# Two-layer trunk with a gated MLP, attention mixer and product-key experts

A Trainium2 kernel in Tile, and a series of changes to it. Each change is traced through the code, then its result is given.

Each of two layers runs `mixer` and then `peer`, while one `Stream` loads weight tiles in the order of `entries`, splits those of kinds "w" and "v" into high and low halves in the pools `wp` and `vp`, and hands these out through `get()`. The mixer projects the normalized input into a gated MLP branch and attention operands, and runs twelve attention units as a software pipeline of `s1`, `s2` and `s3` with side generators in between. The `peer` part computes key scores, picks the best candidates, builds gate tables in DRAM and mixes expert rows, densely for 384 tokens and by gathers for the other 128. Matmuls accumulate in PSUM pools, the Scalar and Vector engines copy results out, and the scheduler orders all accesses by data dependencies and by the slots of each tag.

## The inputs

The reference program's inputs, by name, type and shape:

~~~text
x: float32 [1, 512, 1024]
c: float32 [1, 1024]
ada_w: float32 [2, 1024, 6144]
ada_b: float32 [2, 6144]
norm1_g: float32 [2, 1024]
norm2_g: float32 [2, 1024]
w_in: float32 [2, 1024, 2560]
sgu_w: float32 [2, 8, 128, 128]
sgu_b: float32 [2, 8, 128]
out_norm_a: float32 [2, 512]
out_norm_b: float32 [2, 512]
w_out: float32 [2, 1024, 1024]
peer_wq: float32 [2, 1024, 1024]
peer_k1: float32 [2, 128, 64]
peer_k2: float32 [2, 128, 64]
peer_u: float32 [2, 16384, 1024]
peer_v: float32 [2, 16384, 1024]
final_g: float32 [1024]
~~~

## The kernel

This version passes the check below. Parts that the changes do not touch are left out, as marked.

~~~python
from collections import deque
from contextlib import ExitStack
import concourse.bass as bass
import concourse.tile as tile
from concourse import mybir
from concourse._compat import with_exitstack
from concourse.masks import make_identity
F32 = mybir.dt.float32
F32R = mybir.dt.float32r
F16 = mybir.dt.float16
BF16 = mybir.dt.bfloat16
U32 = mybir.dt.uint32
I32 = mybir.dt.int32
AF = mybir.ActivationFunctionType
ALU = mybir.AluOpType
AX = mybir.AxisListType
PSUM = bass.MemoryType.PSUM
DRAM = bass.MemoryType.DRAM
P = 128
L = 2
NC = 8
T = 512
H = 8
NK = 128
EPS = 1e-6
PRE = 60
RAW1 = 5
RAW2 = 3
GAB = 3
AHEAD = 5
SDELAY = 4.0
SEND = 0.0
HP = 50
LAG2, LAG3 = 1, 1
RCUT = 2
TAIL = 2
SIDES = [["p1"], ["g0", "p2"], ["p3", "g1"], ["g2", "g3"]]
ADA_AFTER = [[0, 4, 0, 4, 0, 4, 2, 2, 2] + [2] * 4 + [2] * 8 + [2, 3] * 4, [0] * 2 + [2] * 6 + [1] * 20]
TD = 384
GSC = 8192.0
NEG = -3.0e38
ROWS = [16, 8, 5, 4, 3, 2, 2, 2] + [1] * 8
STARTS = [sum(ROWS[:i]) for i in range(16)]
NCAND = sum(ROWS)
class Stream:
    def __init__(self, tc, raw, part, entries, dma_ahead, prep_ahead, start=None):
        self.tc, self.nc = tc, tc.nc
        self.raw, self.part = deque(raw), part
        self.src, self.loaded, self.ready, self.plain = deque(entries), deque(), deque(), deque()
        self.da, self.pa = dma_ahead, prep_ahead
        self.start, self.held, self.preps = start, RAW1 if start else 0, 3 if start else 0
    def _load(self):
        kind, ap = self.src.popleft()
        r = self.raw[0].tile([P, 1024], F32, tag="raw", name="raw")
        self.raw.rotate(-1)
        r = r[:, : ap.shape[-1]]
        if self.held:
            self.held -= 1
            self.start("dma", self.nc.gpsimd.dma_start(r, ap))
        else:
            self.nc.sync.dma_start(r, ap)
        if kind == "a":
            self.plain.append(r)
        else:
            self.loaded.append((kind, r))
    def _prep(self):
        kind, r = self.loaded.popleft()
        pool = self.part[kind]
        hi = pool.tile([P, 1024], F32R, tag=f"{kind}hi", name=f"{kind}hi")
        lo = pool.tile([P, 1024], F32R, tag=f"{kind}lo", name=f"{kind}lo")
# ... lines 71 to 80 left out
    def fill(self):
        while True:
            if self.loaded and len(self.ready) < self.pa and self.loaded[0][0] in self.part:
                self._prep()
            elif self.src and len(self.loaded) + len(self.plain) < self.da:
                self._load()
            else:
                return
    def get_plain(self):
        while not self.plain:
            self._load()
        r = self.plain.popleft()
        self.fill()
        return r
    def get(self):
        if not self.ready:
            while not self.loaded:
                self._load()
            self._prep()
        t = self.ready.popleft()
        self.fill()
        return t
@with_exitstack
def tile_trunk(ctx, tc, a, dbg=None):
    nc = tc.nc
    V, S, G, PE = nc.vector, nc.scalar, nc.gpsimd, nc.tensor
    table = [None]
    def table_set(name):
        table[0] = tc.keep_in_program_order(S.preload_act_table_set(name)).ins.name
    LN_EXP = "natural_log_exp_and_others"
# ... lines 111 to 125 left out
    def act(out, in_, func, **kw):
        i = S.activation(out, in_, func, **kw)
        tc.add_manual_dep(i.ins, table[0], mybir.DependencyInfo(mybir.DependencyClass.NoSync, mybir.DependencyReason.DATA), reason="table set")
        return i
    def after(i, name):
        tc.add_manual_dep(i.ins, name, mybir.DependencyInfo(mybir.DependencyClass.NoSync, mybir.DependencyReason.DATA), reason="order")
    def dump(name, t):
        if dbg is not None and name in dbg:
            nc.sync.dma_start(dbg[name], t)
    const = ctx.enter_context(tc.tile_pool(name="const", bufs=1))
    keep = ctx.enter_context(tc.tile_pool(name="keep", bufs=1))
    rawp = ctx.enter_context(tc.tile_pool(name="rawp", bufs=RAW1))
    wp = ctx.enter_context(tc.tile_pool(name="wp", bufs=3))
    dram = ctx.enter_context(tc.tile_pool(name="dram", bufs=1, space=DRAM))
    ones = const.tile([P, P], F32, name="ones")
    G.memset(ones, 1.0)
    negones = const.tile([P, P], F32, name="negones")
    G.memset(negones, -1.0)
    negtri = const.tile([P, P], F32, name="negtri")
    G.affine_select(out=negtri, in_=negones, pattern=[[-1, P]], compare_op=ALU.is_ge, fill=0.0, base=0, channel_multiplier=1)
    negones_r = const.tile([P, P], F32R, name="negones_r")
    S.activation(negones_r, negones, AF.Copy)
    negtri_r = const.tile([P, P], F32R, name="negtri_r")
    S.activation(negtri_r, negtri, AF.Copy)
    blk = const.tile([P, P], F32, name="blk")
# ... lines 151 to 153 left out
    eps = const.tile([P, 1], F32, name="eps")
    G.memset(eps, EPS)
    ident = const.tile([P, P], F16, name="ident")
    make_identity(nc, ident)
    ident32 = const.tile([P, P], F32, name="ident32")
    make_identity(nc, ident32)
    identb = const.tile([P, P], BF16, name="identb")
    make_identity(nc, identb)
    hide = const.tile([P, P], BF16, name="hide")
    G.memset(hide, -1.0e30)
    G.affine_select(out=hide, in_=hide, pattern=[[-1, P]], compare_op=ALU.is_ge, fill=0.0, base=0, channel_multiplier=1)
    ioT = const.tile([P, NK, 2], F16, name="ioT")
    G.iota(ioT, pattern=[[1, NK], [0, 2]], base=0, channel_multiplier=0, allow_small_or_imprecise_dtypes=True)
    xT = keep.tile([P, NC, T], F32, name="xT")
    gv = keep.tile([P, 5, NC], F32, name="gv")
    nc.gpsimd.dma_start(gv, a["gv"])
    ong = keep.tile([P, L, NC], F32, name="ong")
    nc.gpsimd.dma_start(ong, a["ong"])
    adab = keep.tile([P, L, 48], F32, name="adab")
    nc.gpsimd.dma_start(adab, a["ada_b"])
    ca = keep.tile([P, NC], F32, name="ca")
    nc.sync.dma_start(ca, a["cT"])
    t1 = keep.tile([P, NC], F32, name="t1")
# ... lines 177 to 181 left out
    mod = [keep.tile([P, 48], F32, name=f"mod{l}") for l in range(L)]
    svec = [keep.tile([P, 2, NC], F32, name=f"svec{l}") for l in range(L)]
    hhi = keep.tile([P, NC, T], F32R, name="hhi")
    hlo = keep.tile([P, NC, T], F32R, name="hlo")
    hhi32 = hhi.bitcast(F32)
    SECTIONS = [
# ... lines 188 to 190 left out
    row_kept = dram.tile([P, 1024], F32, name="row_kept")
    class Ada:
        def __init__(self, l, tiles, pool, tmp, psum, tag):
            self.todo, self.tiles, self.behind = deque(SECTIONS[l]), tiles, None
            self.row = pool.tile([P, 1024], F32, name="row")
            self.junk = pool.tile([P, 1024], BF16, name="junkm")
# ... lines 197 to 199 left out
            for e in range(2):
                d = tmp.tile([P, 4, P], F32, tag="sq", name="diag", bufs=4)
                V.tensor_tensor(d, ident32.unsqueeze(1).to_broadcast([P, 4, P]), ca[:, 4 * e : 4 * e + 4].unsqueeze(2).to_broadcast([P, 4, P]), op=ALU.mult)
                ps = psum.tile([P, T], F32, tag=tag, name="rowps")
# ... lines 204 to 206 left out
        def tile(self):
            if not self.todo:
                return
            l, s, c = self.todo.popleft()
            col = s * 8 + c
            i = V.scalar_tensor_tensor(self.junk, self.tiles(), 1.0, self.row, ALU.mult, ALU.mult, accum_out=mod[l][:, col : col + 1])
            if self.behind is not None:
                after(i, self.behind)
            if l == 0 and s < 2:
                if s == 1 and c % 2 == 1:
                    self.finish(l, 0, c - 1, 2)
                    self.finish(l, 1, c - 1, 2)
            elif c == NC - 1:
                self.finish(l, s, 0, NC)
        def finish(self, l, s, c, n):
            q = slice(s * 8 + c, s * 8 + c + n)
            V.tensor_add(mod[l][:, q], mod[l][:, q], adab[:, l, q])
            if s in (1, 4):
                k = s // 3
                V.scalar_tensor_tensor(svec[l][:, k, c : c + n], mod[l][:, q], 1.0, gv[:, 2 * k + l, c : c + n], ALU.add, ALU.mult)
    def run(gen):
        for _ in gen:
            pass
    rstd = keep.tile([P, T], F32, name="rstd")
    tails = {}
    class Rms:
        def __init__(self, tmp, psum, tag, sq_tag=None, pairs=3):
            self.pairs = pairs
            self.kw = dict(tag=sq_tag) if sq_tag else dict(tag="sq", bufs=4)
            self.tmp, self.ps, self.n, self.sq = tmp, psum.tile([P, T], F32, tag=tag, name="ssq"), 0, None
        def step(self, c):
            sq = self.tmp.tile([P, T], F32, name="sq", **self.kw)
            square = S.activation(sq, xT[:, c, :], AF.Square).ins.name
            if self.sq is None and self.n < self.pairs:
                self.sq = sq
                return square
            if self.sq is not None:
                V.tensor_add(sq, sq, self.sq)
            PE.matmul(self.ps, ones, sq, start=(self.n == 0), stop=(c == NC - 1))
            self.sq, self.n = None, self.n + 1
            if c == NC - 1:
                m, t = (self.tmp.tile([P, T], F32, name="sq", **self.kw) for _ in range(2))
                rsqrt(rstd, self.ps, 1024.0, m, t, RCUT)
            return square
    def modulated(l, k, tmp, chunks=range(NC)):
        for c in chunks:
            h = tmp.tile([P, T], F32, tag="sq", name="hpre", bufs=4)
            V.scalar_tensor_tensor(h, xT[:, c, :], svec[l][:, k, c : c + 1], rstd, ALU.mult, ALU.mult)
            sh = mod[l][:, 24 * k + c : 24 * k + c + 1]
            j = S.activation(hhi[:, c, :], h, AF.Identity, bias=sh)
            i = V.scalar_tensor_tensor(hlo[:, c, :], h, sh, hhi32[:, c, :], ALU.add, ALU.subtract)
            if c == chunks[0]:
                tails["dve2"], tails["act2"] = i.ins.name, j.ins.name
    def mm3(ps, w, c, m, first, last, n=T):
        sl = slice(c * P, (c + 1) * P)
        PE.matmul(ps, w[0][:, sl], hhi[:, m, :n], start=first, stop=False)
        PE.matmul(ps, w[0][:, sl], hlo[:, m, :n], start=False, stop=False)
        PE.matmul(ps, w[1][:, sl], hhi[:, m, :n], start=False, stop=last)
    def mixer(l, ws):
        with ExitStack() as st:
            mx = st.enter_context(tc.tile_pool(name="mx", bufs=1))
            tmp = st.enter_context(tc.tile_pool(name="mxt", bufs=2))
            pj = st.enter_context(tc.tile_pool(name="pj", bufs=3, space=PSUM))
            pz = st.enter_context(tc.tile_pool(name="pz", bufs=2, space=PSUM))
            py = st.enter_context(tc.tile_pool(name="py", bufs=1, space=PSUM))
# ... lines 272 to 276 left out
            def wget():
                t = ws.get()
                for _ in range(ADA_AFTER[l][gets[0]]):
                    ad.tile()
                gets[0] += 1
                return t
            wT = mx.tile([P, 8, P], F32, name="wT")
            nc.gpsimd.dma_start(wT, a["sgu_w"][l])
            G.affine_select(out=wT, in_=wT, pattern=[[0, 8], [1, P]], compare_op=ALU.is_ge, fill=0.0, base=0, channel_multiplier=-1)
            bT = mx.tile([P, 4, P], F32, name="bT")
            nc.gpsimd.dma_start(bT, a["sgu_b"][l])
            va = mx.tile([P, 4, T], F32, name="va")
            vb = mx.tile([P, 4, T], F32, name="vb")
            uT = mx.tile([P, 4, T], F32, name="uT")
            qT, kT = [None] * 4, [None] * 4
            yb = mx.tile([P, 4, T], F32, name="yb")
            y = [uT[:, c, :] for c in range(4)] + [yb[:, c, :] for c in range(4)]
            def natural(dst, func):
                ps = [pj.tile([P, T], F32, tag="pj", name="pnat") for _ in range(3)] + [py.tile([P, T], F32, tag="y", name="pnat")]
                for pr in range(4):
                    w = wget()
                    for cc in range(2):
                        c = 2 * pr + cc
                        ww = slice(cc * T, (cc + 1) * T)
                        for tb in range(4):
                            tt = slice(tb * P, (tb + 1) * P)
                            PE.matmul(ps[tb], hhi[:, c, tt], w[0][:, ww], start=(c == 0), stop=False)
                            PE.matmul(ps[tb], hhi[:, c, tt], w[1][:, ww], start=False, stop=False)
                            PE.matmul(ps[tb], hlo[:, c, tt], w[0][:, ww], start=False, stop=(c == 7))
                            if tb % 2 == 1:
                                yield
                for tb in range(4):
                    S.activation(dst[:, tb, :], ps[tb], func)
            def block(dst, func, scale=1.0):
                w = wget()
                ps = pj.tile([P, T], F32, tag="pj", name="pblk")
                for c in range(NC):
                    mm3(ps, w, c, c, c == 0, c == NC - 1)
                    if c % 2 == 1:
                        yield
                S.activation(dst, ps, func, scale=scale)
            def front():
# ... lines 319 to 323 left out
                for _ in range(4):
                    ad.tile()
                pn = [pj.tile([P, T], F32, tag="pj", name="pnat") for _ in range(3)] + [py.tile([P, T], F32, tag="y", name="pnat")]
                pu = [pz.tile([P, 2, T], F32, tag="z", name="pu") for _ in range(2)]
# ... lines 328 to 348 left out
            if l == 0:
                front()
            else:
                run(natural(va, AF.Gelu_apprx_tanh))
            for tb in range(4):
                v3 = va[:, tb, :].rearrange("p (g d) -> p g d", g=8)
                mu = tmp.tile([P, 8], F32, tag="mu", name="mu")
# ... lines 356 to 358 left out
                sq = tmp.tile([P, T], F32, tag="sq", name="sqv", bufs=4)
                S.activation(sq, va[:, tb, :], AF.Square)
                if tb == 0:
                    vs = mx.tile([P, 4, 8], F32, name="vs")
                V.tensor_reduce(vs[:, tb, :], sq.rearrange("p (g d) -> p g d", g=8), axis=AX.X, op=ALU.add)
            for j in range(3 if l == 0 else 0, 4):
                run(block(uT[:, j, :], AF.Gelu_apprx_tanh))
            table_set(LN_EXP)
            rs, m, t = (mx.tile([P, 4, 8], F32, name=f"rs{k}") for k in range(3))
# ... lines 368 to 374 left out
            def group_rms(c):
                sq = tmp.tile([P, T], F32, tag="sq", name="sqg", bufs=4)
                V.tensor_mul(sq, y[c], y[c])
                ps = pj.tile([P, T], F32, tag="pj", name="gss")
                PE.matmul(ps, blk, sq, start=True, stop=True)
                r = tmp.tile([P, T], F32, tag="gr", name="gr")
                m, t = (tmp.tile([P, T], F32, tag="sq", name="sqg", bufs=4) for _ in range(2))
                rsqrt(r, ps, 64.0, m, t)
                V.scalar_tensor_tensor(y[c], y[c], ong[:, l, c : c + 1], r, ALU.mult, ALU.mult)
            def split_y(c):
                S.activation(hhi[:, c, :], y[c], AF.Copy)
                V.tensor_sub(hlo[:, c, :], y[c], hhi32[:, c, :])
            run(natural(vb, AF.Copy))
            def gmlp(j):
                ps = pj.tile([P, T], F32, tag="pj", name="psg")
                for n in range(4):
                    for e in range(2):
                        g = 2 * j + e
                        PE.matmul(ps[64 * e : 64 * e + 64, n * P : (n + 1) * P], va[:, n, g * 64 : (g + 1) * 64], wT[:, g, :], start=True, stop=True)
                sg = tmp.tile([P, 4, P], F32, tag="sq", name="sg", bufs=4)
                V.tensor_tensor(sg, ps.rearrange("p (n t) -> p n t", n=4), bT[:, j : j + 1, :].to_broadcast([P, 4, P]), op=ALU.add)
                V.tensor_mul(y[j], y[j], sg.rearrange("p n t -> p (n t)"))
                yield
                group_rms(j)
                yield
            def qk(j):
                qT[j] = mx.tile([P, T], F32, tag="qT", name="qT", bufs=2)
                kT[j] = mx.tile([P, T], F32, tag="kT", name="kT", bufs=2)
                yield from block(qT[j], AF.Copy, 0.125)
                yield from block(kT[j], AF.Copy)
            run(qk(0))
            UN = [[(3, 0), (2, P)], [(1, 0)], [(0, 0)]]
            units = [(j, u) for j in range(4) for u in range(3)]
            state = {}
            ypair = [None] * 4
            NB = LAG2 + 3
            def head_rows(e):
                return slice(64 * e, 64 * e + 64)
            def s1(k):
                j, u = units[k]
                n = sum(T - P * i for i, _ in UN[u])
                z = pz.tile([P, 2, T], F32, tag="z", name="z")
                for i, o in UN[u]:
                    for e in range(2):
                        rows = head_rows(e)
                        PE.matmul(z[:, e, o : o + T - P * i], kT[j][rows, i * P : (i + 1) * P], qT[j][rows, i * P :], start=(o == 0), stop=False, skip_group_check=True)
                for i, o in UN[u]:
                    for e in range(2):
                        PE.matmul(z[:, e, o : o + P], identb, hide, start=False, stop=True, skip_group_check=True)
                pt = tmp.tile([P, 2, T], F32, tag="pt", name="pt", bufs=1)
                act(pt[:, :, :n], z[:, :, :n], AF.Abs)
                act(pt[:, :, :n], pt[:, :, :n], AF.Exp, scale=-1.0)
                act(pt[:, :, :n], pt[:, :, :n], AF.Ln, bias=1.0)
                V.scalar_tensor_tensor(pt[:, :, :n], z[:, :, :n], 0.0, pt[:, :, :n], ALU.max, ALU.add)
                w, bufs = (T, 1) if u == 2 else (T - P, 3)
                ph = tmp.tile([P, 2, w], F32R, tag=f"ph{w}", name="ph", bufs=bufs)
                pl = tmp.tile([P, 2, w], F32R, tag=f"pl{w}", name="pl", bufs=bufs)
                S.activation(ph[:, :, :n], pt[:, :, :n], AF.Copy)
                V.tensor_sub(pl[:, :, :n], pt[:, :, :n], ph.bitcast(F32)[:, :, :n])
                p3 = None
                if u == 0:
                    p3 = tmp.tile([P, 2, P], F32, tag="p3", name="p3", bufs=2)
                    V.tensor_copy(p3, pt[:, :, 0:P])
                state[k] = [z, n, p3, [ph, pl], None]
            def s2(k):
                j, u = units[k]
                z, n, _, parts, _ = state[k]
                for x in parts:
                    for e in range(2):
                        PE.matmul(z[:, e, :n], negtri_r, x[:, e, :n], start=False, stop=True, skip_group_check=True)
                for i, o in UN[u]:
                    w = T - P * i
                    for k2 in range(k - u, k + 1):
                        for i2, o2 in UN[units[k2][1]]:
                            if i2 <= i:
                                continue
                            w2 = T - P * i2
                            split = w2 > P
                            for x in state[k2][3] if split else [state[k2][2]]:
                                for e in range(2):
                                    PE.matmul(z[:, e, o + w - w2 : o + w], negones_r if split else negones, x[:, e, o2 : o2 + w2], start=False, stop=True, skip_group_check=True)
                at = tmp.tile([P, 2, T], F32, tag="at", name="at", bufs=2)
                act(at[:, :, :n], z[:, :, :n], AF.Exp)
                state[k][4] = at
            def s3(k):
                j, u = units[k]
                if u == 0:
                    ypair[j] = py.tile([P, T], F32, tag="y", name="ypair")
                for i, o in UN[u]:
                    for e in range(2):
                        h = 2 * j + e
                        PE.matmul(ypair[j][head_rows(e), i * P :], vb[:, i, h * 64 : (h + 1) * 64], state[k][4][:, e, o : o + T - P * i], start=(i == 3), stop=(i == 0), skip_group_check=True)
                if u == 2:
                    S.activation(y[4 + j], ypair[j], AF.Copy)
                    group_rms(4 + j)
                    for c in {2: (0, 1, 2, 4, 5, 6), 3: (3, 7)}.get(j, ()):
                        split_y(c)
            def side(j):
                for x in SIDES[j]:
                    yield from (gmlp if x[0] == "g" else qk)(int(x[1]))
            sides = [side(j) for j in range(4)]
            def out_head():
                pout = pz.tile([P, 2, T], F32, tag="z", name="pout")
                for d in range(2):
                    head.append((d, wget(), pout[:, d, :]))
                for c in (0, 1, 2, 4, 5, 6, 3):
                    for _, w, ps in head:
                        mm3(ps, w, c, c, c == 0, False)
                    yield
            head = []
            oh = out_head()
            N = len(units)
            for k in range(N + LAG2 + LAG3):
                if k < N:
                    if k % 3 == 0 and k:
                        run(sides[k // 3 - 1])
                    s1(k)
                elif k == N:
                    run(sides[3])
# ... lines 494 to 497 left out
                if k < N:
                    for _ in range(4):
                        next(sides[k // 3], None)
                else:
                    for _ in range(4):
                        next(oh, None)
            run(oh)
            rms = Rms(tmp, py, "y")
            def out_block(d, ps):
                V.scalar_tensor_tensor(xT[:, d, :], ps, mod[l][:, 16 + d : 17 + d], xT[:, d, :], ALU.mult, ALU.add)
                rms.step(d)
            for _, w, ps in head:
                mm3(ps, w, 7, 7, False, True)
            for d, _, ps in head:
                out_block(d, ps)
            for d in range(2, NC):
                w, ps = wget(), pj.tile([P, T], F32, tag="pj", name="pout")
                for c in range(NC):
                    mm3(ps, w, c, c, c == 0, c == 7)
                out_block(d, ps)
            ws.raw, ws.da = deque([rawp]), RAW1 - 1
            if l == 0:
                dump("x1", xT)
    PG, NG = list(range(PRE // 4)), list(range(PRE // 4, NK // 4))
    ORDER = []
    for i in range(NK // 4):
        k = sum(1 for b in ORDER[::4] if b >= PRE)
        g = NG[k] if k < min(len(NG), (i * len(NG)) // (NK // 4) + 1) else PG[i - k]
        ORDER += range(4 * g, 4 * g + 4)
    def peer(l, ws, part):
        gd = dram.tile([NK // 4, P, TD // 32, P], F32, name=f"gd{l}")
        sp = dram.tile([PRE, P, TD], F32, name=f"sp{l}")
        with ExitStack() as outer:
            rk = outer.enter_context(tc.tile_pool(name="rk", bufs=1))
            hs = rk.tile([P, 1024], F32, name="hs")
            eid = rk.tile([P, P], I32, name="eid")
            gs = rk.tile([P, P], F32, name="gs")
            with ExitStack() as st:
                route_phase(l, ws, st, gd, sp, hs, eid, gs)
            with ExitStack() as st:
                dense_phase(l, ws, part, st, gd, sp, hs, eid, gs)
        if l == 0:
            dump("x2", xT)
    def route_phase(l, ws, st, gd, sp, hs, eid, gs):
            r1 = st.enter_context(tc.tile_pool(name="r1", bufs=1))
            psA = st.enter_context(tc.tile_pool(name="psA", bufs=3, space=PSUM))
            tv = r1.tile([P, 4, 8, 2, 16], F32, name="tv")
            ti = r1.tile([P, 4, 8, 2, 16], U32, name="ti")
            kb = r1.tile([P, 256], F32, name="kb")
            G.memset(kb, 0.0)
            nc.gpsimd.dma_start(kb[0:64, 0:P], a["k1T"][l])
            nc.gpsimd.dma_start(kb[64:128, P:256], a["k2T"][l])
            prefilled = [0]
            def prefill():
                b = prefilled[0]
                prefilled[0] += 1
                w = ws.get()
                ps = psA.tile([P, T], F32, tag="A", name="pA")
                for c in range(NC):
                    mm3(ps[:, :TD], w, c, c, c == 0, c == NC - 1, TD)
                    yield
                ga = r1.tile([P, TD], F32, tag="ga", name="ga", bufs=GAB)
                S.activation(ga, ps[:, :TD], AF.Gelu_apprx_tanh)
                nc.scalar.dma_start(sp[b], ga)
            with ExitStack() as s1:
                tmp = s1.enter_context(tc.tile_pool(name="rt", bufs=2))
                psS = s1.enter_context(tc.tile_pool(name="psS", bufs=4, space=PSUM))
                modulated(l, 1, tmp)
                first = [(ws.get(), psA.tile([P, T], F32, tag="A", name="pq")) for _ in range(2)]
# ... lines 567 to 569 left out
                for h in range(H):
                    if h < 2:
                        ps = first[h][1]
                    else:
                        w = ws.get()
                        ps = psA.tile([P, T], F32, tag="A", name="pq")
                        for c in range(NC):
                            mm3(ps, w, c, c, c == 0, c == NC - 1)
                    qh = tmp.tile([P, T], F32, tag="qh", name="qh")
                    S.activation(qh, ps, AF.Copy)
                    for t2 in (1, 0):
                        sc = psS.tile([P, 2, 256], F32, tag="S", name="sc")
                        for j in range(2):
                            tb = 2 * t2 + j
                            PE.matmul(sc[:, j, :], qh[:, tb * P : (tb + 1) * P], kb, start=True, stop=True)
                        ss = tmp.tile([P, 4, P], F32, tag="ss", name="ss", bufs=4)
                        S.activation(ss, sc.rearrange("p a (b n) -> p (a b) n", b=2), AF.Copy)
                        for r in range(4):
                            tb, b = 2 * t2 + r // 2, r % 2
                            v, ix, row = tv[:, tb, h, b, :], ti[:, tb, h, b, :], ss[:, r, :]
                            V.max(v[:, 0:8], row)
                            V.max_index(ix[:, 0:8], v[:, 0:8], row)
                            V.match_replace(row, v[:, 0:8], row, NEG)
                            V.max(v[:, 8:16], row)
                            V.max_index(ix[:, 8:16], v[:, 8:16], row)
                    if h == 0:
                        for half in range(2):
                            ph = psS.tile([P, 4, P], F32, tag="S", name="ph")
                            for c in range(4):
                                m = 4 * half + c
                                PE.matmul(ph[:, c, :], hhi32[:, m, TD:], ident32, start=True, stop=False)
                                PE.matmul(ph[:, c, :], hlo.bitcast(F32)[:, m, TD:], ident32, start=False, stop=True)
                            S.activation(hs[:, half * T : (half + 1) * T], ph, AF.Copy)
                    if h % 2 == 1:
                        run(prefill())
            if l == 0:
                dump("tv", tv)
                dump("ti", ti)
            with ExitStack() as s2:
                cs = s2.enter_context(tc.tile_pool(name="cs", bufs=1))
                tmp = s2.enter_context(tc.tile_pool(name="ct", bufs=1))
                oh = s2.enter_context(tc.tile_pool(name="oh", bufs=2))
                stg = s2.enter_context(tc.tile_pool(name="stg", bufs=2))
                psG = s2.enter_context(tc.tile_pool(name="psG", bufs=3, space=PSUM))
                psT = s2.enter_context(tc.tile_pool(name="psT", bufs=2, space=PSUM))
                stE = cs.tile([P, 16, P], F16, name="stE")
                ioJ = cs.tile([P, 16, P], F16, name="ioJ")
                for i in range(16):
                    G.memset(stE[:, i, :], float(STARTS[i]))
                    G.memset(ioJ[:, i, :], float(i))
                idx = [None] * 4
                def tree(t, out, op=ALU.add):
                    for n in (8, 4, 2):
                        V.tensor_tensor(t[:, 0:n, :], t[:, 0:n, :], t[:, n : 2 * n, :], op=op)
                    V.tensor_tensor(out, t[:, 0, :], t[:, 1, :], op=op)
                def route(tb):
                    i1 = cs.tile([P, 16, 8], F16, tag="i1", name="i1")
                    i2 = cs.tile([P, 16, 8], F16, tag="i2", name="i2")
                    V.tensor_copy(i1, ti[:, tb, :, 0, :].rearrange("p h i -> p i h"))
                    V.tensor_copy(i2, ti[:, tb, :, 1, :].rearrange("p h i -> p i h"))
                    d1 = cs.tile([P, 16, 8], F16, tag="d1", name="d1")
                    V.tensor_copy(d1[:, 0, :], i1[:, 0, :])
                    V.tensor_sub(d1[:, 1:16, :], i1[:, 1:16, :], i1[:, 0:15, :])
                    cand = tmp.tile([P, 8, NCAND], F32, tag="cand", name="cand")
                    for i in range(8):
                        n = ROWS[i]
                        V.tensor_tensor(cand[:, :, STARTS[i] : STARTS[i] + n], tv[:, tb, :, 1, 0:n], tv[:, tb, :, 0, i : i + 1].to_broadcast([P, 8, n]), op=ALU.add)
                    V.tensor_tensor(cand[:, :, STARTS[8] :], tv[:, tb, :, 0, 8:16], tv[:, tb, :, 1, 0:1].to_broadcast([P, 8, 8]), op=ALU.add)
                    yield 2.0
                    sc = tmp.tile([P, 8, 16], F32, tag="sc2", name="sc2")
                    ps = tmp.tile([P, 8, 16], U32, tag="pos", name="pos")
# ... lines 641 to 648 left out
                    ex = tmp.tile([P, 8, 16], F32, tag="ex", name="ex")
                    V.tensor_tensor(ex, sc, sc[:, :, 0:1].to_broadcast([P, 8, 16]), op=ALU.subtract)
                    S.activation(ex, ex, AF.Exp)
                    pf = tmp.tile([P, 1, P], F16, tag="pf", name="pf")
                    V.tensor_copy(pf[:, 0, :], ps.rearrange("p h k -> p (h k)"))
                    pk = tmp.tile([P, 4, P], F16, tag="pk", name="pk", bufs=1)
                    ge = tmp.tile([P, 16, P], F16, tag="ge", name="ge")
# ... lines 656 to 659 left out
                    ex1 = tmp.tile([P, 16, P], F16, tag="ex1", name="ex1")
# ... lines 661 to 666 left out
                    bb = tmp.tile([P, 1, P], F16, tag="bb", name="bb")
# ... lines 668 to 671 left out
                    ex2 = tmp.tile([P, 16, P], F16, tag="ex1", name="ex2")
# ... lines 673 to 679 left out
                    sm = tmp.tile([P, 8], F32, tag="sm", name="sm")
# ... lines 681 to 694 left out
                    pt = psT.tile([P, 4, P], F32, tag="T", name="pt")
                    for k in range(4):
                        PE.matmul(pt[:, k, :], pk[:, k, :], ident, start=True, stop=True)
                    it = cs.tile([P, 4, P], F16, tag="it", name="it", bufs=2)
# ... lines 699 to 701 left out
                def build(tb):
                    for q in range(4):
                        sg = stg.tile([P, NK, 32], F32, tag="sg", name="sg")
                        for e in range(2):
# ... lines 706 to 709 left out
                            o1 = oh.tile(pairs, F16, tag="o1", name="o1")
                            o2 = oh.tile(pairs, F16, tag="o2", name="o2", bufs=1)
                            gh = oh.tile(pairs, F16, tag="gh", name="gh")
                            gl = oh.tile(pairs, F16, tag="gl", name="gl")
# ... lines 714 to 719 left out
                            for t4 in range(4):
                                pg = psG.tile([P, 4, NK], F32, tag="G", name="pg")
# ... lines 722 to 728 left out
                def routing():
                    yield from route(3)
                    yield from route(0)
                    for tb in range(3):
                        if tb < 2:
                            yield from route(tb + 1)
                        yield from build(tb)
                TOTAL = (4 * 22.0 + 24 * 4.4) / 0.93
# ... lines 737 to 747 left out
    def dense_phase(l, ws, part, st, gd, sp, hs, eid, gs):
            vp = st.enter_context(tc.tile_pool(name="vp", bufs=3))
            gp = st.enter_context(tc.tile_pool(name="gp", bufs=2))
            wk = st.enter_context(tc.tile_pool(name="wk", bufs=2))
            rows = st.enter_context(tc.tile_pool(name="rows", bufs=5))
            pa = st.enter_context(tc.tile_pool(name="pa", bufs=2, space=PSUM))
            pv = st.enter_context(tc.tile_pool(name="pv", bufs=1, space=PSUM))
            part["v"] = vp
            gts = {}
            def load_g(g):
                gts[g] = gt = gp.tile([P, TD // 32, 4, 32], F32, tag="gt", name="gt")
                nc.sync.dma_start(gt.rearrange("p q j t -> p q (j t)"), gd[g])
            load_g(ORDER[0] // 4)
            rawd = st.enter_context(tc.tile_pool(name="rawd", bufs=RAW2))
            ws.raw = deque([rawp] * RAW1 + [rawd] * RAW2)
            ws.fill()
            ys = wk.tile([P, 1024], F32, name="ys", bufs=1)
            dots = wk.tile([P, P], F32, name="dots", bufs=1)
            wsp = wk.tile([P, P], F32, name="wsp", bufs=1)
            junk = wk.tile([P, 1024], BF16, name="junk", bufs=1)
            def gather(table, k, held=False):
                r = rows.tile([P, 1024], F32, tag="rows", name="rows")
                if held:
                    tc.keep_in_program_order(V.memset(r[:, 0:1], 0.0))
                tails["dma"] = G.indirect_dma_start(out=r, out_offset=None, in_=table, in_offset=bass.IndirectOffsetOnAxis(ap=eid[:, k : k + 1], axis=0)).ins.name
                return r
            def chosen():
                NB = 4
                n = P // NB
                def u(k):
                    r = gather(a[f"u{l}"], k, k < 5)
                    tc.keep_in_program_order(V.scalar_tensor_tensor(junk, r, 1.0, hs, ALU.mult, ALU.mult, accum_out=dots[:, k : k + 1]))
                def v(k):
                    r = gather(a[f"v{l}"], k)
                    if k == 0:
                        V.tensor_scalar_mul(ys, r, wsp[:, 0:1])
                    else:
                        tc.keep_in_program_order(V.scalar_tensor_tensor(ys, r, wsp[:, k : k + 1], ys, ALU.mult, ALU.add))
# ... lines 786 to 797 left out
            def background():
                yield from chosen()
# ... lines 800 to 803 left out
            def slot(f):
                prog[0] += f
                while prog[1] < total * (prog[0] - SDELAY) / (slots - SDELAY - SEND):
                    k = next(bg, None)
                    if k is None:
                        break
                    prog[1] += k
            def hidden(b):
                ga = wk.tile([P, TD], F32, tag="ga", name="gar", bufs=AHEAD)
                if b < PRE:
                    nc.sync.dma_start(ga, sp[b])
                else:
                    w = ws.get()
                    ps = pa.tile([P, T], F32, tag="A", name="pA2")
# ... lines 818 to 823 left out
            def weights(b, ga):
                g, j = b // 4, b % 4
                if g not in gts:
                    load_g(g)
                g3 = ga.rearrange("p (q t) -> p q t", t=32)
                V.tensor_mul(g3, g3, gts[g][:, :, j, :])
                whi = wk.tile([P, TD], F32R, tag="whi", name="whi", bufs=3)
                wlo = wk.tile([P, TD], F32R, tag="wlo", name="wlo", bufs=3)
                S.activation(whi, ga, AF.Copy)
                V.tensor_sub(wlo, ga, whi.bitcast(F32))
                return whi, wlo
            yp = [[pv.tile([P, T], F32, tag=f"Y{2 * tb + e}", name="yp") for e in range(2)] for tb in range(TD // P)]
            def mix(i, tb, w, vt):
                tt = slice(tb * P, (tb + 1) * P)
                for wq, vq in ((0, 0), (0, 1), (1, 0)):
                    for e in range(2):
                        PE.matmul(yp[tb][e], w[wq][:, tt], vt[vq][:, e * T : (e + 1) * T], start=(i == 0 and wq + vq == 0), stop=(i == NK - 1 and wq == 1))
# ... lines 841 to 843 left out
            for i in range(NK):
                if i + AHEAD - 1 < NK:
                    hid.append(hidden(ORDER[i + AHEAD - 1]))
                if hid:
                    nxt.append(weights(*hid.pop(0)))
                cur = nxt.pop(0)
                ws.da = min(RAW1 + RAW2 - 2, RAW1 - 1 + i // 2)
                vt = ws.get()
                slot(1.0)
                if i < NK - TAIL:
                    for tb in range(TD // P):
                        mix(i, tb, cur, vt)
                else:
                    last.append((i, cur, vt))
            run(bg)
            yn = []
            for tb in range(TD // P):
                for i, cur, vt in last:
                    mix(i, tb, cur, vt)
                y = rows.tile([P, 1024], F32, tag="rows", name="yn")
                S.activation(y[:, 0:T], yp[tb][0], AF.Copy)
                V.tensor_copy(y[:, T:], yp[tb][1])
                yn.append(y)
            yn.append(ys)
            rms = Rms(rows, pa, "A", "rows", pairs=0)
            table_set(LN_EXP)
            for c in range(NC):
                ps = pv.tile([P, T], F32, tag=f"Y{c % 6}", name="pT")
                for tb in range(4):
                    PE.transpose(ps[:, tb * P : (tb + 1) * P], yn[tb][:, c * P : (c + 1) * P], ident32)
                tails["dve"] = V.scalar_tensor_tensor(xT[:, c, :], ps, mod[l][:, 40 + c : 41 + c], xT[:, c, :], ALU.mult, ALU.add).ins.name
                tails["act"] = rms.step(c)
            del part["v"]
            ws.raw = None
    for l in range(L):
        part = {"w": wp}
        entries, rest = [], [a["ada_w"][t] for t in SECTIONS[l]]
        tiles = [a["w_all"][l, k] for k in range(28)]
        if l == 0:
            entries = [("a", t) for t in rest[:4]]
            del rest[:4]
            tiles[0:7] = [x for k in range(4) for x in (tiles[k], a["w_u"][k])]
        for k, t in enumerate(tiles):
            entries.append(("w", t))
            entries += [("a", t) for t in rest[: ADA_AFTER[l][k]]]
            del rest[: ADA_AFTER[l][k]]
        assert not rest
        for h in range(H):
            entries.append(("w", a["w_all"][l, 28 + h]))
            if h % 2 == 1:
                entries.append(("w", a["ut"][l, h // 2]))
        entries += [("w", a["ut"][l, b]) for b in range(H // 2, PRE)]
        for i in range(NK + AHEAD - 1):
            if i < NK and ORDER[i] >= PRE:
                entries.append(("w", a["ut"][l, ORDER[i]]))
            if i >= AHEAD - 1:
                b = ORDER[i - AHEAD + 1]
                entries.append(("v", a[f"v{l}"][b * P : (b + 1) * P, :]))
        ws = Stream(tc, [rawp], part, entries, RAW1 - 1, 2, (lambda k, i: after(i, tails[k])) if l else None)
        mixer(l, ws)
        peer(l, ws, part)
    for c in range(NC):
        V.scalar_tensor_tensor(xT[:, c, :], xT[:, c, :], gv[:, 4, c : c + 1], rstd, ALU.mult, ALU.mult)
        (nc.sync, nc.scalar)[c % 2].dma_start(a["out"][:, c, :], xT[:, c, :])
def layout(x, c, ada_w, ada_b, norm1_g, norm2_g, w_in, sgu_w, sgu_b, out_norm_a, out_norm_b, w_out, peer_wq, peer_k1, peer_k2, peer_u, peer_v, final_g):
    import numpy as np
    A = lambda v: np.asarray(v)
# ... lines 911 to 920 left out
    def blocks(w):
        n = w.shape[1] // P
        return w.reshape(NC, P, n, P).transpose(2, 1, 0, 3).reshape(n, P, 1024)
    def natural(w):
        return w.reshape(4, 2, P, T).transpose(0, 2, 1, 3).reshape(4, P, 1024)
    allw = []
    for l in range(L):
        w = w_in[l]
        q, k = blocks(w[:, 1024:1536]), blocks(w[:, 1536:2048])
        qk = np.stack([q, k], axis=1).reshape(8, P, 1024)
        allw.append(np.concatenate([natural(w[:, 512:1024]), blocks(w[:, 0:512]), natural(w[:, 2048:2560]), qk, blocks(w_out[l]), blocks(peer_wq[l])]))
    r["w_all"] = np.stack(allw)
# ... lines 933 to 941 left out
def kernel(**inputs):
    import concourse.bacc as _bacc
    from concourse.bass_utils import run_bass_kernel_spmd as _run
    arrays = layout(**inputs)
    nc = _bacc.Bacc("TRN2", target_bir_lowering=False, num_devices=1)
    aps = {k: nc.dram_tensor(f"in_{k}", v.shape, mybir.dt.from_np(v.dtype), kind="ExternalInput").ap() for k, v in arrays.items()}
    aps["out"] = nc.dram_tensor("out_y", (P, NC, T), F32, kind="ExternalOutput").ap()
    with tile.TileContext(nc, schedule_with_timeline_sim=True) as tc:
        tile_trunk(tc, aps)
    r = _run(nc, [{f"in_{k}": v for k, v in arrays.items()}], core_ids=[0])
    y = r.results[0]["out_y"]
    return y.transpose(1, 0, 2).reshape(1024, T).T.reshape(1, T, 1024)
~~~

## The check

Each version is built for the chip and then run in the instruction-level simulator with its race detector on. The run must end, and the outputs must be finite and agree with the reference within bounds. A version can fail by a data race (a PSUM bank conflict among them), a semaphore race, a deadlock, NaN or inf, wrong values, a read of memory that it has not written, or a refusal by the build. The simulator fills memory that was never written with NaN and refuses most reads of bytes that still belong to an earlier tile. Tile gives a tile its slot at its first write; tiles of one tag take their slots in the order in which the code first writes them, while other ready work may be reordered; a deadlock over slots is found when the kernel is built.

## Change 1, to the kernel above

~~~diff
--- before.py
+++ after.py
@@ -878,7 +878,7 @@
     for l in range(L):
         part = {"w": wp}
         entries, rest = [], [a["ada_w"][t] for t in SECTIONS[l]]
-        tiles = [a["w_all"][l, k] for k in range(28)]
+        tiles = [a["w_all"][l, k] for k in (*range(8), 12, 13, *range(8, 12), *range(14, 28))]
         if l == 0:
             entries = [("a", t) for t in rest[:4]]
             del rest[:4]
~~~

The change reorders the weight list `tiles`, so that entries 12 and 13 of `w_all` are streamed ahead of entries 8 to 11 in both layers. Two things are to be checked: whether the order of `wget()` calls by `natural(vb, AF.Copy)` and `qk(0)` matches the new order of `tiles`, and whether the layer-0 splice into `tiles[0:7]` and the `ADA_AFTER` placement still line up with their consumers.

In layer 1 `run(natural(va, AF.Gelu_apprx_tanh))` calls `wget()` four times and the four `uT` blocks call it once each, which uses positions 0 to 7 of `tiles`. `run(natural(vb, AF.Copy))` stands above `run(qk(0))`, so `vb` takes positions 8 to 11 and `qk(0)` takes 12 and 13. In `w_all`, entries 8 to 11 are `natural(w[:, 2048:2560])`, the value weights; 12 and 13 are the first q and k blocks. The new list has 12, 13, 8, 9 at positions 8 to 11, then 10, 11. So `vb` is built from q, k and two value tiles, and `qT[0]` and `kT[0]` from value tiles. All are [128, 1024], so nothing refuses them.

The splice into `tiles[0:7]` uses entries 0 to 3 and `w_u`, which the reorder leaves in place; it shifts the rest by one. `ADA_AFTER[l][k]` places `a` entries by position, `wget()` takes them by its running count, and they pass through the separate queue `plain`, so this place holds. Attention still multiplies wrong queries, keys and values.

Verdict: it gives wrong values.

Result: the version gave wrong values.

~~~text
output 0 (1, 512, 1024): relative error 1.058e+00 (under 2e-2 is asked for); farthest at (0, 12, 137): 23.008264541625977 for -1.7803990840911865
~~~

## Change 2, to the kernel above

~~~diff
--- before.py
+++ after.py
@@ -34,7 +34,8 @@
 LAG2, LAG3 = 1, 1
 RCUT = 2
 TAIL = 2
-SIDES = [["p1"], ["g0", "p2"], ["p3", "g1"], ["g2", "g3"]]
+SIDES = [["vb", "p1"], ["g0", "p2", "g1"], ["p3", "g2", "g3"], ["oh"]]
+STEPS = [4, 5, 8] + [4] * 6 + [2, 2, 2, 2, 2]
 ADA_AFTER = [[0, 4, 0, 4, 0, 4, 2, 2, 2] + [2] * 4 + [2] * 8 + [2, 3] * 4, [0] * 2 + [2] * 6 + [1] * 20]
 TD = 384
 GSC = 8192.0
@@ -372,10 +373,10 @@
             if l == 0:
                 dump("va", va)
                 dump("uT", uT)
-            def group_rms(c):
+            def group_rms(c, pool=pj, tag="pj"):
                 sq = tmp.tile([P, T], F32, tag="sq", name="sqg", bufs=4)
                 V.tensor_mul(sq, y[c], y[c])
-                ps = pj.tile([P, T], F32, tag="pj", name="gss")
+                ps = pool.tile([P, T], F32, tag=tag, name="gss")
                 PE.matmul(ps, blk, sq, start=True, stop=True)
                 r = tmp.tile([P, T], F32, tag="gr", name="gr")
                 m, t = (tmp.tile([P, T], F32, tag="sq", name="sqg", bufs=4) for _ in range(2))
@@ -384,7 +385,6 @@
             def split_y(c):
                 S.activation(hhi[:, c, :], y[c], AF.Copy)
                 V.tensor_sub(hlo[:, c, :], y[c], hhi32[:, c, :])
-            run(natural(vb, AF.Copy))
             def gmlp(j):
                 ps = pj.tile([P, T], F32, tag="pj", name="psg")
                 for n in range(4):
@@ -466,42 +466,41 @@
                         PE.matmul(ypair[j][head_rows(e), i * P :], vb[:, i, h * 64 : (h + 1) * 64], state[k][4][:, e, o : o + T - P * i], start=(i == 3), stop=(i == 0), skip_group_check=True)
                 if u == 2:
                     S.activation(y[4 + j], ypair[j], AF.Copy)
-                    group_rms(4 + j)
-                    for c in {2: (0, 1, 2, 4, 5, 6), 3: (3, 7)}.get(j, ()):
-                        split_y(c)
-            def side(j):
-                for x in SIDES[j]:
-                    yield from (gmlp if x[0] == "g" else qk)(int(x[1]))
-            sides = [side(j) for j in range(4)]
+                    group_rms(4 + j, *((py, "y") if j == 3 else ()))
+                    if j >= 2:
+                        split_y(4 + j)
             def out_head():
-                pout = pz.tile([P, 2, T], F32, tag="z", name="pout")
+                for c in (0, 4, 1, 5, 2, 3):
+                    split_y(c)
                 for d in range(2):
-                    head.append((d, wget(), pout[:, d, :]))
-                for c in (0, 1, 2, 4, 5, 6, 3):
+                    head.append((d, wget(), pj.tile([P, T], F32, tag="pj", name="pout")))
+                for c in (0, 4, 1, 5, 2, 3, 6):
                     for _, w, ps in head:
                         mm3(ps, w, c, c, c == 0, False)
                     yield
+            def side(j):
+                for x in SIDES[j]:
+                    if x == "vb":
+                        yield from natural(vb, AF.Copy)
+                    elif x == "oh":
+                        yield from out_head()
+                    else:
+                        yield from (gmlp if x[0] == "g" else qk)(int(x[1]))
             head = []
-            oh = out_head()
+            sides = [side(j) for j in range(4)]
             N = len(units)
             for k in range(N + LAG2 + LAG3):
                 if k < N:
                     if k % 3 == 0 and k:
                         run(sides[k // 3 - 1])
                     s1(k)
-                elif k == N:
-                    run(sides[3])
                 if 0 <= k - LAG2 < N:
                     s2(k - LAG2)
                 if 0 <= k - LAG2 - LAG3 < N:
                     s3(k - LAG2 - LAG3)
-                if k < N:
-                    for _ in range(4):
-                        next(sides[k // 3], None)
-                else:
-                    for _ in range(4):
-                        next(oh, None)
-            run(oh)
+                for _ in range(STEPS[k]):
+                    next(sides[min(k // 3, 3)], None)
+            run(sides[3])
             rms = Rms(tmp, py, "y")
             def out_block(d, ps):
                 V.scalar_tensor_tensor(xT[:, d, :], ps, mod[l][:, 16 + d : 17 + d], xT[:, d, :], ALU.mult, ALU.add)
@@ -878,7 +877,7 @@
     for l in range(L):
         part = {"w": wp}
         entries, rest = [], [a["ada_w"][t] for t in SECTIONS[l]]
-        tiles = [a["w_all"][l, k] for k in range(28)]
+        tiles = [a["w_all"][l, k] for k in (*range(8), 12, 13, *range(8, 12), *range(14, 28))]
         if l == 0:
             entries = [("a", t) for t in rest[:4]]
             del rest[:4]
~~~

The change moves `natural(vb, AF.Copy)` and `out_head()` into the side generators paced by `STEPS`, puts `pout` in `pj`, and reorders `tiles` to match. Two things are to be checked: whether `vb` is completely written, in code order, before `s3(0)` reads it, and whether the weights held in `head` and those prepared ahead can share the three slots of `wp` without a circular wait.

`natural(vb, AF.Copy)` yields twice per chunk over eight chunks, 16 times; its copies into `vb` come on the seventeenth `next`. `s3(0)` runs at k = 2, ahead of that turn's steps, after 4 + 5 = 9. Its matmuls, which read `vb[:, 3]` first, therefore stand in the code before the copies.

The circle follows. The fourth accumulator of `natural` holds the only slot of `y`. `ypair[0]` needs that slot for the first matmul of `s3(0)`. The slot is freed once the copy with `tb` = 3 has read the accumulator. That copy overwrites `vb[:, 3, :]`, so it must follow the earlier reads by `s3(0)`, which wait for the slot. Behind this, units 0 and 1 keep both `at` slots, units 2 and 3 both `z` slots, and the weight stream backs up.

In `wp`, a preparation behind the two `head` weights waits for the last reader of one of them, `mm3(ps, w, 7, 7, False, True)`, whose inputs need no weight prepared later than those held: no second circle. Reading `vb` unwritten is a further fault, but the build stops first.

Verdict: it deadlocks.

Result: the version deadlocked.

~~~text
DeadlockException: Deadlock detected!
Tile ypair_888 (needed by I-889, InstMatmult from kernel.py::466) is waiting for a slot of tag 'y' of pool 'py' (bufs=1); all of that tag's slots are held by pnat_748.
Tile at_1063 (needed by I-1064, InstActivation from kernel.py::128) is waiting for a slot of tag 'at' (without tag= or offset=, a tile's tag is its name) of pool 'mxt' (bufs=2); all of that tag's slots are held by at_805, at_886.
Tile z_1122 (needed by I-1123, InstMatmult from kernel.py::420) is waiting for a slot of tag 'z' (without tag= or offset=, a tile's tag is its name) of pool 'pz' (bufs=2); all of that tag's slots are held by z_1029, z_862.
[cut]
~~~

## Change 3, to the kernel above

~~~diff
--- before.py
+++ after.py
@@ -34,7 +34,8 @@
 LAG2, LAG3 = 1, 1
 RCUT = 2
 TAIL = 2
-SIDES = [["p1"], ["g0", "p2"], ["p3", "g1"], ["g2", "g3"]]
+SIDES = [["vb", "p1"], ["g0", "p2", "g1"], ["p3", "g2", "g3"], ["oh"]]
+STEPS = [8, 9, 8] + [4] * 6 + [2, 2, 2, 2, 2]
 ADA_AFTER = [[0, 4, 0, 4, 0, 4, 2, 2, 2] + [2] * 4 + [2] * 8 + [2, 3] * 4, [0] * 2 + [2] * 6 + [1] * 20]
 TD = 384
 GSC = 8192.0
@@ -372,10 +373,10 @@
             if l == 0:
                 dump("va", va)
                 dump("uT", uT)
-            def group_rms(c):
+            def group_rms(c, pool=pj, tag="pj"):
                 sq = tmp.tile([P, T], F32, tag="sq", name="sqg", bufs=4)
                 V.tensor_mul(sq, y[c], y[c])
-                ps = pj.tile([P, T], F32, tag="pj", name="gss")
+                ps = pool.tile([P, T], F32, tag=tag, name="gss")
                 PE.matmul(ps, blk, sq, start=True, stop=True)
                 r = tmp.tile([P, T], F32, tag="gr", name="gr")
                 m, t = (tmp.tile([P, T], F32, tag="sq", name="sqg", bufs=4) for _ in range(2))
@@ -384,7 +385,6 @@
             def split_y(c):
                 S.activation(hhi[:, c, :], y[c], AF.Copy)
                 V.tensor_sub(hlo[:, c, :], y[c], hhi32[:, c, :])
-            run(natural(vb, AF.Copy))
             def gmlp(j):
                 ps = pj.tile([P, T], F32, tag="pj", name="psg")
                 for n in range(4):
@@ -466,48 +466,49 @@
                         PE.matmul(ypair[j][head_rows(e), i * P :], vb[:, i, h * 64 : (h + 1) * 64], state[k][4][:, e, o : o + T - P * i], start=(i == 3), stop=(i == 0), skip_group_check=True)
                 if u == 2:
                     S.activation(y[4 + j], ypair[j], AF.Copy)
-                    group_rms(4 + j)
-                    for c in {2: (0, 1, 2, 4, 5, 6), 3: (3, 7)}.get(j, ()):
-                        split_y(c)
-            def side(j):
-                for x in SIDES[j]:
-                    yield from (gmlp if x[0] == "g" else qk)(int(x[1]))
-            sides = [side(j) for j in range(4)]
+                    group_rms(4 + j, *((py, "y") if j == 3 else ()))
+                    if j >= 2:
+                        split_y(4 + j)
             def out_head():
-                pout = pz.tile([P, 2, T], F32, tag="z", name="pout")
+                for c in (0, 4, 1, 5, 2, 3):
+                    split_y(c)
+                ws.pa = 1
                 for d in range(2):
-                    head.append((d, wget(), pout[:, d, :]))
-                for c in (0, 1, 2, 4, 5, 6, 3):
+                    head.append((d, wget(), pj.tile([P, T], F32, tag="pj", name="pout")))
+                for c in (0, 4, 1, 5, 2, 3, 6):
                     for _, w, ps in head:
                         mm3(ps, w, c, c, c == 0, False)
                     yield
+            def side(j):
+                for x in SIDES[j]:
+                    if x == "vb":
+                        yield from natural(vb, AF.Copy)
+                    elif x == "oh":
+                        yield from out_head()
+                    else:
+                        yield from (gmlp if x[0] == "g" else qk)(int(x[1]))
             head = []
-            oh = out_head()
+            sides = [side(j) for j in range(4)]
             N = len(units)
             for k in range(N + LAG2 + LAG3):
                 if k < N:
                     if k % 3 == 0 and k:
                         run(sides[k // 3 - 1])
                     s1(k)
-                elif k == N:
-                    run(sides[3])
                 if 0 <= k - LAG2 < N:
                     s2(k - LAG2)
                 if 0 <= k - LAG2 - LAG3 < N:
                     s3(k - LAG2 - LAG3)
-                if k < N:
-                    for _ in range(4):
-                        next(sides[k // 3], None)
-                else:
-                    for _ in range(4):
-                        next(oh, None)
-            run(oh)
+                for _ in range(STEPS[k]):
+                    next(sides[min(k // 3, 3)], None)
+            run(sides[3])
             rms = Rms(tmp, py, "y")
             def out_block(d, ps):
                 V.scalar_tensor_tensor(xT[:, d, :], ps, mod[l][:, 16 + d : 17 + d], xT[:, d, :], ALU.mult, ALU.add)
                 rms.step(d)
             for _, w, ps in head:
                 mm3(ps, w, 7, 7, False, True)
+            ws.pa = 2
             for d, _, ps in head:
                 out_block(d, ps)
             for d in range(2, NC):
@@ -878,7 +879,7 @@
     for l in range(L):
         part = {"w": wp}
         entries, rest = [], [a["ada_w"][t] for t in SECTIONS[l]]
-        tiles = [a["w_all"][l, k] for k in range(28)]
+        tiles = [a["w_all"][l, k] for k in (*range(8), 12, 13, *range(8, 12), *range(14, 28))]
         if l == 0:
             entries = [("a", t) for t in rest[:4]]
             del rest[:4]
~~~

The change moves `natural(vb, AF.Copy)` and `out_head()` into side generators paced by `STEPS`, puts `pout` in `pj`, reorders `tiles`, and lowers `ws.pa` while `head` is held. Two things are to be checked: whether `STEPS` completes the writes of `vb` before `s3(0)` reads it, and whether the slots of `wp`, `pj` and `py` suffice while `head` holds two weights and two accumulators.

`natural(vb, AF.Copy)` yields 16 times, and the seventeenth `next` issues its four copies into `vb`. `STEPS[0] + STEPS[1]` is 8 + 9 = 17, all spent before k = 2, where `s3(0)` first reads `vb`. The copy with `tb` = 3 also frees the single `y` slot before `ypair[0]` needs it. `qk(0)` runs first and takes entries 12 and 13, then `vb` takes 8 to 11, which is the new order of `tiles`.

By k = 9, where `run(sides[2])` stands, the last projection has ended, so `split_y` may overwrite `hhi`. With `ws.pa = 1`, the first `wget()` of `out_head()` leaves at most one weight ready, and the second takes it and prepares one: two held plus one is three `wp` slots. The two `pout` tiles leave one of three `pj` slots, which serves `group_rms(6)`. `group_rms(7)` uses `y`, free after the copy of `ypair[3]`; `Rms` follows it there. Chunk 6 is the seventh step, at k = 12, after its `split_y` at k = 10.

Verdict: it passes the check.

Result: the version passed the check.

## Change 4, on top of change 3

~~~diff
--- before.py
+++ after.py
@@ -879,7 +879,7 @@
     for l in range(L):
         part = {"w": wp}
         entries, rest = [], [a["ada_w"][t] for t in SECTIONS[l]]
-        tiles = [a["w_all"][l, k] for k in (*range(8), 12, 13, *range(8, 12), *range(14, 28))]
+        tiles = [a["w_all"][l, k] for k in range(28)]
         if l == 0:
             entries = [("a", t) for t in rest[:4]]
             del rest[:4]
~~~

The change restores the plain order `range(28)` for the weight list `tiles`, leaving the side generators and `STEPS` as they are. Two things are to be checked: whether `qk(0)` and `natural(vb, AF.Copy)` each receive their own weights from `wget()` in that order, and whether the `a` entries placed by `ADA_AFTER` still arrive in the order in which `ad.tile()` takes them.

`run(qk(0))` stands above the creation of `sides`, and "vb" is the first item of `SIDES[0]`. In layer 1, after eight `wget()` calls for `va` and `uT`, the two `block` calls of `qk(0)` take positions 8 and 9, and `natural(vb, AF.Copy)` takes 10 to 13. With `range(28)` these positions hold the entries of the same numbers. Entries 8 to 11 are the value weights from `natural(w[:, 2048:2560])`, and 12 and 13 are the first q and k blocks. `qT[0]` and `kT[0]` are thus projected with value tiles 8 and 9. `vb` multiplies chunks 0 to 3 by entries 10 and 11, which hold the rows of chunks 4 to 7, and chunks 4 to 7 by q and k blocks.

The `a` entries are placed after position k by `ADA_AFTER[l][k]` and taken by count in `wget()`, through their own queue `plain`; their order does not depend on which weight sits at a position. All weight tiles share one shape, so the build accepts them. Every head then uses a wrong `vb`, and the output is wrong.

Verdict: it gives wrong values.

Result: the version gave wrong values.

~~~text
output 0 (1, 512, 1024): relative error 1.055e+00 (under 2e-2 is asked for); farthest at (0, 86, 785): -16.895427703857422 for 12.333271026611328
~~~

## Change 5, to the kernel above

~~~diff
--- before.py
+++ after.py
@@ -543,10 +543,9 @@
             psA = st.enter_context(tc.tile_pool(name="psA", bufs=3, space=PSUM))
             tv = r1.tile([P, 4, 8, 2, 16], F32, name="tv")
             ti = r1.tile([P, 4, 8, 2, 16], U32, name="ti")
-            kb = r1.tile([P, 256], F32, name="kb")
-            G.memset(kb, 0.0)
-            nc.gpsimd.dma_start(kb[0:64, 0:P], a["k1T"][l])
-            nc.gpsimd.dma_start(kb[64:128, P:256], a["k2T"][l])
+            kb = r1.tile([P, P], F32, name="kb")
+            nc.gpsimd.dma_start(kb[0:64, :], a["k1T"][l])
+            nc.gpsimd.dma_start(kb[64:128, :], a["k2T"][l])
             prefilled = [0]
             def prefill():
                 b = prefilled[0]
@@ -561,7 +560,7 @@
                 nc.scalar.dma_start(sp[b], ga)
             with ExitStack() as s1:
                 tmp = s1.enter_context(tc.tile_pool(name="rt", bufs=2))
-                psS = s1.enter_context(tc.tile_pool(name="psS", bufs=4, space=PSUM))
+                psS = s1.enter_context(tc.tile_pool(name="psS", bufs=2, space=PSUM))
                 modulated(l, 1, tmp)
                 first = [(ws.get(), psA.tile([P, T], F32, tag="A", name="pq")) for _ in range(2)]
                 for c in range(NC):
@@ -577,16 +576,16 @@
                             mm3(ps, w, c, c, c == 0, c == NC - 1)
                     qh = tmp.tile([P, T], F32, tag="qh", name="qh")
                     S.activation(qh, ps, AF.Copy)
-                    for t2 in (1, 0):
-                        sc = psS.tile([P, 2, 256], F32, tag="S", name="sc")
-                        for j in range(2):
-                            tb = 2 * t2 + j
-                            PE.matmul(sc[:, j, :], qh[:, tb * P : (tb + 1) * P], kb, start=True, stop=True)
-                        ss = tmp.tile([P, 4, P], F32, tag="ss", name="ss", bufs=4)
-                        S.activation(ss, sc.rearrange("p a (b n) -> p (a b) n", b=2), AF.Copy)
-                        for r in range(4):
-                            tb, b = 2 * t2 + r // 2, r % 2
-                            v, ix, row = tv[:, tb, h, b, :], ti[:, tb, h, b, :], ss[:, r, :]
+                    sc = psS.tile([P, 2, 4, P], F32, tag="S", name="sc")
+                    for tb in range(4):
+                        for b in range(2):
+                            rows = slice(64 * b, 64 * b + 64)
+                            PE.matmul(sc[:, b, tb, :], qh[rows, tb * P : (tb + 1) * P], kb[rows, :], start=True, stop=True)
+                    for b in range(2):
+                        ss = tmp.tile([P, 4, P], F32, tag="ss", name="ss", bufs=8)
+                        S.activation(ss, sc[:, b], AF.Copy)
+                        for tb in range(4):
+                            v, ix, row = tv[:, tb, h, b, :], ti[:, tb, h, b, :], ss[:, tb, :]
                             V.max(v[:, 0:8], row)
                             V.max_index(ix[:, 0:8], v[:, 0:8], row)
                             V.match_replace(row, v[:, 0:8], row, NEG)
@@ -594,7 +593,7 @@
                             V.max_index(ix[:, 8:16], v[:, 8:16], row)
                     if h == 0:
                         for half in range(2):
-                            ph = psS.tile([P, 4, P], F32, tag="S", name="ph")
+                            ph = psA.tile([P, 4, P], F32, tag="A", name="ph")
                             for c in range(4):
                                 m = 4 * half + c
                                 PE.matmul(ph[:, c, :], hhi32[:, m, TD:], ident32, start=True, stop=False)
~~~

The change packs `kb` into 128 columns, computes the scores as 64-row matmuls into a two-bank `sc`, halves the `bufs` of `psS`, and moves `ph` to `psA`. Two things are to be checked: whether matmuls from different row halves of `qh` and `kb` write different PSUM banks, and whether the three slots of `psA` can serve `first` and both `ph` tiles without a circular wait.

`sc[:, b]` is 4 × 128 floats, 2048 bytes, one bank. Matmuls with `b` = 0 read rows 0 to 63 of `qh` and `kb` and write bank 0 of the slot; those with `b` = 1 read rows 64 to 127 and write bank 1. On its page "PSUM — Partial Sum Buffer", the Trainium skill forbids two row tiles in one bank at the same time; here each bank has one row half. The old `kb` was block diagonal, so only products with zero are dropped, and the two DMAs fill all of the new `kb`. The Vector instructions read `ss[:, tb, :]`, copied from `sc[:, b]`, with the same `tb` and `b` as `tv`. PSUM needs 2 × 2 + 3 = 7 of 8 banks.

`first` holds two `A` slots, and the first `ph` takes the third. Head 0's `S.activation(qh, ps, AF.Copy)` comes before either `ph` and frees its slot, and each `ph` is freed by its copy into `hs`. Head 1's `pq` waits only for its own copy into the second `qh` slot. No copy needs a later `A` tile, so the tag keeps turning.

Verdict: it passes the check.

Result: the version passed the check.

## Change 6, on top of change 5

~~~diff
--- before.py
+++ after.py
@@ -28,6 +28,7 @@
 RAW2 = 3
 GAB = 3
 AHEAD = 5
+WITH = [0, 1, 1, 2, 1, 2, 1, 2]
 SDELAY = 4.0
 SEND = 0.0
 HP = 50
@@ -599,7 +600,7 @@
                                 PE.matmul(ph[:, c, :], hhi32[:, m, TD:], ident32, start=True, stop=False)
                                 PE.matmul(ph[:, c, :], hlo.bitcast(F32)[:, m, TD:], ident32, start=False, stop=True)
                             S.activation(hs[:, half * T : (half + 1) * T], ph, AF.Copy)
-                    if h % 2 == 1:
+                    for _ in range(WITH[h]):
                         run(prefill())
             if l == 0:
                 dump("tv", tv)
~~~

The change replaces the single `prefill()` after each odd head by `WITH[h]` calls after head `h`, ten in all instead of four. Two things are to be checked: whether each `ws.get()` in the head loop and in `prefill()` receives the entry meant for it from `entries`, and whether the `psA` slots rotate freely among `pq`, `ph` and the added `pA` tiles.

`entries` holds, after the mixer's weights, 28, 29, `ut` 0, 30, 31, `ut` 1, 32, 33, `ut` 2, 34, 35, then `ut` 3 onward: one `ut` entry per odd head. `get()` hands weights out strictly in that order. `first` takes 28 and 29, and the prefill after head 1 takes `ut` 0. Head 2 takes 30. `WITH[2]` is 1, so `prefill()` then takes 31, the query weight of head 3, and stores the Gelu of its product in `sp[1]`. Head 3 takes `ut` 1 as its query weight, and its two prefills take 32 and 33 into `sp[2]` and `sp[3]`. Head 4 gets `ut` 2, head 5 gets 35, and heads 6 and 7 get `ut` 5 and `ut` 7.

The `A` slots are not at fault: each `pq`, `ph` and `pA` is freed by a copy to SBUF that waits for no later `A` tile. All weights have one shape, so the build and the slots accept the exchange. Heads 3 to 7 score with wrong queries, and `sp[1]` to `sp[4]` hold values made from query weights where `hidden` reads expert activations.

Verdict: it gives wrong values.

Result: the version gave wrong values.

~~~text
output 0 (1, 512, 1024): relative error 3.973e-01 (under 2e-2 is asked for); farthest at (0, 477, 25): 14.352584838867188 for -0.0827537328004837
~~~

## Change 7, on top of change 5

~~~diff
--- before.py
+++ after.py
@@ -28,6 +28,7 @@
 RAW2 = 3
 GAB = 3
 AHEAD = 5
+WITH = [0, 1, 1, 2, 1, 2, 1, 2]
 SDELAY = 4.0
 SEND = 0.0
 HP = 50
@@ -593,13 +594,13 @@
                             V.max_index(ix[:, 8:16], v[:, 8:16], row)
                     if h == 0:
                         for half in range(2):
-                            ph = psA.tile([P, 4, P], F32, tag="A", name="ph")
+                            ph = psS.tile([P, 4, P], F32, tag="S", name="ph")
                             for c in range(4):
                                 m = 4 * half + c
                                 PE.matmul(ph[:, c, :], hhi32[:, m, TD:], ident32, start=True, stop=False)
                                 PE.matmul(ph[:, c, :], hlo.bitcast(F32)[:, m, TD:], ident32, start=False, stop=True)
                             S.activation(hs[:, half * T : (half + 1) * T], ph, AF.Copy)
-                    if h % 2 == 1:
+                    for _ in range(WITH[h]):
                         run(prefill())
             if l == 0:
                 dump("tv", tv)
@@ -887,11 +888,15 @@
             entries += [("a", t) for t in rest[: ADA_AFTER[l][k]]]
             del rest[: ADA_AFTER[l][k]]
         assert not rest
+        ut = [("w", a["ut"][l, b]) for b in range(PRE)]
+        heads = [("w", a["w_all"][l, 28 + h]) for h in range(H)]
+        entries += heads[:2]
         for h in range(H):
-            entries.append(("w", a["w_all"][l, 28 + h]))
-            if h % 2 == 1:
-                entries.append(("w", a["ut"][l, h // 2]))
-        entries += [("w", a["ut"][l, b]) for b in range(H // 2, PRE)]
+            if h >= 2:
+                entries.append(heads[h])
+            entries += ut[: WITH[h]]
+            del ut[: WITH[h]]
+        entries += ut
         for i in range(NK + AHEAD - 1):
             if i < NK and ORDER[i] >= PRE:
                 entries.append(("w", a["ut"][l, ORDER[i]]))
~~~

The change runs `WITH[h]` prefills after head `h`, rebuilds `entries` around the same list, and returns `ph` to `psS`. Two things are to be checked: whether the sequence of `heads` and `ut` entries equals the sequence of `ws.get()` calls, including the two made for `first`, and whether `sc` and `ph`, which differ in size, can share the two slots of tag `S`.

`heads[:2]` gives 28 and 29, the two `ws.get()` calls of `first`. Then `WITH` = [0, 1, 1, 2, 1, 2, 1, 2] yields: `ut` 0 after head 1; 30, `ut` 1; 31, `ut` 2, 3; 32, `ut` 4; 33, `ut` 5, 6; 34, `ut` 7; 35, `ut` 8, 9. The head loop makes its own `ws.get()` only for `h` from 2 up, and then `WITH[h]` prefills, each with one `ws.get()`. Both sequences agree item by item, and `prefilled[0]` counts from 0, so `sp[b]` receives `ut` b. The remaining 50 entries follow by `entries += ut`.

A slot of tag `S` has the size of the larger tile: `sc` is 2 × 4 × 128 floats, 4096 bytes, two banks. Two slots make 4 banks, and with the 3 of `psA` 7 of 8. `ph` uses one bank of its slot. At head 0 the order is `sc`, `ph`, `ph`. `sc` is freed by two copies into `ss`, which has 8 slots, and each `ph` by its copy into `hs`. None of these copies reads a later `S` tile, so every waiting tile gets its slot.

Verdict: it passes the check.

Result: the version passed the check.

## Change 8, on top of change 3

~~~diff
--- before.py
+++ after.py
@@ -472,7 +472,6 @@
             def out_head():
                 for c in (0, 4, 1, 5, 2, 3):
                     split_y(c)
-                ws.pa = 1
                 for d in range(2):
                     head.append((d, wget(), pj.tile([P, T], F32, tag="pj", name="pout")))
                 for c in (0, 4, 1, 5, 2, 3, 6):
@@ -508,7 +507,6 @@
                 rms.step(d)
             for _, w, ps in head:
                 mm3(ps, w, 7, 7, False, True)
-            ws.pa = 2
             for d, _, ps in head:
                 out_block(d, ps)
             for d in range(2, NC):
~~~

The change removes the two assignments to `ws.pa` around the life of `head`, so the stream keeps preparing two weights ahead throughout the mixer. Two things are to be checked: whether the two weights held in `head` and those prepared by `fill()` can share the three slots of `wp` without a circular wait, and whether the matmuls on chunk 7 can be reached while a preparation waits for its slot.

After each `get()`, `fill()` prepares until `ready` holds at most two weights. Call the entries w20 onward. When `head` holds w20 and w21, w22 sits in the third slot of `wp` and w23 may be prepared. The weights before w20 were last read by projections that had ended in code order before `run(sides[2])` at k = 9, so they give up their slots. w23 has no slot until the readers of w20 or w21 end, that is, until `mm3(ps, w, 7, 7, False, True)`. A tile takes its slot at its first write, so w23 occupies nothing in `wp` meanwhile.

That matmul needs chunk 7 of `hhi` and `hlo` from `split_y(7)`, which follows `group_rms(7)`, `ypair[3]`, the last units and `qT[3]`, `kT[3]`. Besides w20 and w21, already written, this path reads only weights prepared before them, and no further `wget()` stands between. The write of w23 depends on the path and the path never on w23, while other ready work may pass the waiting write. The matmuls on chunk 7 run, a slot comes free, and w23 is written.

Verdict: it passes the check.

Result: the version passed the check.
